# Up-projection seven-product scheme: sign of one token difference, paired gate and value combines, scratch layout and combine counts

A Trainium2 kernel in raw Bass, reviewed for correctness before it was run.

## The reference

~~~python
import math
import jax, jax.numpy as jnp
from jax import lax
import numpy as np
D_MODEL = 1024
BATCH = 1
SEQ = 512
DEPTH = 2
HEAD_DIM = 64
N_HEADS = D_MODEL // HEAD_DIM
MOBA_HEADS = N_HEADS // 4
DIL_HEADS = N_HEADS - MOBA_HEADS
SB_HEAD_DIM = 128
SB_HEADS = D_MODEL // SB_HEAD_DIM
MOBA_BLOCK = 256
MOBA_TOPK = 3
DILATED_PAIRS = ((128, 1), (512, 4), (2048, 16))
Q_BLOCK = 128
SB_GROUP_BLOCKS = 8
SB_CUM = 64
FFN_DIM = ((8 * D_MODEL // 3 + 127) // 128) * 128
CONV_WIDTH = 3
ROPE_THETA = 10000.0
LN_EPS = 1e-5
N_EVEN = (DEPTH + 1) // 2
N_ODD = DEPTH // 2
DEEPNORM_ALPHA = (2 * DEPTH) ** 0.25
DEEPNORM_BETA = (8 * DEPTH) ** -0.25
kernel_name = "hybrid_moba_dilated_stickbreak_convffn"
def layer_norm(x, g, b):
    xf = x.astype(jnp.float32)
    mu = jnp.mean(xf, axis=-1, keepdims=True)
    var = jnp.mean(jnp.square(xf - mu), axis=-1, keepdims=True)
    y = (xf - mu) * lax.rsqrt(var + LN_EPS) * g.astype(jnp.float32) + b.astype(jnp.float32)
    return y.astype(x.dtype)
def rope_tables(S):
    inv = 1.0 / (ROPE_THETA ** (jnp.arange(0, HEAD_DIM, 2, dtype=jnp.float32) / HEAD_DIM))
    ang = jnp.arange(S, dtype=jnp.float32)[:, None] * inv[None, :]
    return jnp.cos(ang), jnp.sin(ang)
def apply_rope(x, cos, sin):
    half = HEAD_DIM // 2
    c = cos.astype(x.dtype)
    s = sin.astype(x.dtype)
    x1, x2 = x[..., :half], x[..., half:]
    return jnp.concatenate([x1 * c - x2 * s, x2 * c + x1 * s], axis=-1)
def split_heads(h, w_qkv, n_heads, head_dim):
    B, S, _ = h.shape
    qkv = (h @ w_qkv).reshape(B, S, 3, n_heads, head_dim)
    qkv = qkv.transpose(2, 0, 3, 1, 4)
    return qkv[0], qkv[1], qkv[2]
def merge_heads(o):
    B, H, S, dh = o.shape
    return o.transpose(0, 2, 1, 3).reshape(B, S, H * dh)
def pad_seq(a, Sp):
    S = a.shape[2]
    return jnp.pad(a, ((0, 0), (0, 0), (0, Sp - S), (0, 0)))
def moba_attention(q, k, v):
    B, H, S, dh = q.shape
    Sp = -(-S // MOBA_BLOCK) * MOBA_BLOCK
    q, k, v = pad_seq(q, Sp), pad_seq(k, Sp), pad_seq(v, Sp)
    NB = Sp // MOBA_BLOCK
    kb = k.reshape(B, H, NB, MOBA_BLOCK, dh)
    vb = v.reshape(B, H, NB, MOBA_BLOCK, dh)
    k_sel_count = min(MOBA_TOPK, NB - 1)
    qblk_all = jnp.arange(Sp) // MOBA_BLOCK
    if k_sel_count > 0:
        kmean = jnp.mean(kb.astype(jnp.float32), axis=3).astype(k.dtype)
        gate = jnp.einsum('bhsd,bhnd->bhsn', q, kmean).astype(jnp.float32)
        past = jnp.arange(NB)[None, :] < qblk_all[:, None]
        gate = jnp.where(past, gate, -jnp.inf)
        _, sel = lax.top_k(gate, k_sel_count)
    bi = jnp.arange(B)[:, None, None, None]
    hi = jnp.arange(H)[None, :, None, None]
    def block(c):
        start = c * Q_BLOCK
        qc = lax.dynamic_slice_in_dim(q, start, Q_BLOCK, axis=2)
        pos = start + jnp.arange(Q_BLOCK)
        own = start // MOBA_BLOCK
        k_own = lax.dynamic_index_in_dim(kb, own, axis=2, keepdims=False)
        v_own = lax.dynamic_index_in_dim(vb, own, axis=2, keepdims=False)
        kpos = own * MOBA_BLOCK + jnp.arange(MOBA_BLOCK)
        s_own = jnp.einsum('bhqd,bhkd->bhqk', qc, k_own).astype(jnp.float32)
        s_own = jnp.where(kpos[None, :] <= pos[:, None], s_own, -jnp.inf)
        if k_sel_count == 0:
            p = jax.nn.softmax(s_own, axis=-1)
            return jnp.einsum('bhqk,bhkd->bhqd', p.astype(v.dtype), v_own).astype(q.dtype)
        idx = lax.dynamic_slice_in_dim(sel, start, Q_BLOCK, axis=2)
        k_g = kb[bi, hi, idx]
        v_g = vb[bi, hi, idx]
        s_sel = jnp.einsum('bhqd,bhqnkd->bhqnk', qc, k_g).astype(jnp.float32)
        valid = idx < (pos // MOBA_BLOCK)[None, None, :, None]
        s_sel = jnp.where(valid[..., None], s_sel, -jnp.inf)
        n_sel = k_sel_count * MOBA_BLOCK
        s_all = jnp.concatenate([s_sel.reshape(B, H, Q_BLOCK, n_sel), s_own], axis=-1)
        p = jax.nn.softmax(s_all, axis=-1).astype(v.dtype)
        p_sel = p[..., :n_sel].reshape(B, H, Q_BLOCK, k_sel_count, MOBA_BLOCK)
        o = (jnp.einsum('bhqnk,bhqnkd->bhqd', p_sel, v_g)
             + jnp.einsum('bhqk,bhkd->bhqd', p[..., n_sel:], v_own))
        return o.astype(q.dtype)
    out = lax.map(block, jnp.arange(Sp // Q_BLOCK))
    out = out.transpose(1, 2, 0, 3, 4).reshape(B, H, Sp, dh)
    return out[:, :, :S]
def dilated_branch(q, k, v, window, dil):
    B, H, S, dh = q.shape
    n_back = window // dil
    span = dil * Q_BLOCK
    Sp = -(-S // span) * span
    n_sub = Sp // dil
    nb = n_sub // Q_BLOCK
    def to_sub(a):
        a = pad_seq(a, Sp).reshape(B, H, n_sub, dil, dh).transpose(0, 1, 3, 2, 4)
        return a.reshape(B, H, dil, nb, Q_BLOCK, dh)
    def with_prev(a):
        prev = jnp.pad(a[:, :, :, :-1], ((0, 0), (0, 0), (0, 0), (1, 0), (0, 0), (0, 0)))
        return jnp.concatenate([prev, a], axis=4)
    qs = to_sub(q)
    ks = with_prev(to_sub(k))
    vs = with_prev(to_sub(v))
    s = jnp.einsum('bhrnqd,bhrnkd->bhrnqk', qs, ks).astype(jnp.float32)
    qi = jnp.arange(Q_BLOCK)[:, None]
    kj = jnp.arange(2 * Q_BLOCK)[None, :]
    diff = qi - kj + Q_BLOCK
    nidx = jnp.arange(nb)[:, None, None]
    mask = (diff >= 0) & (diff <= n_back) & ((nidx > 0) | (kj >= Q_BLOCK))
    s = jnp.where(mask, s, -jnp.inf)
    lse = jax.nn.logsumexp(s, axis=-1)
    p = jnp.exp(s - lse[..., None]).astype(v.dtype)
    o = jnp.einsum('bhrnqk,bhrnkd->bhrnqd', p, vs)
    o = o.reshape(B, H, dil, n_sub, dh).transpose(0, 1, 3, 2, 4).reshape(B, H, Sp, dh)[:, :, :S]
    lse = lse.reshape(B, H, dil, n_sub).transpose(0, 1, 3, 2).reshape(B, H, Sp)[:, :, :S]
    return o, lse
def dilated_attention(q, k, v):
    outs, lses = [], []
    for window, dil in DILATED_PAIRS:
        o, l = dilated_branch(q, k, v, window, dil)
        outs.append(o)
        lses.append(l)
    w = jax.nn.softmax(jnp.stack(lses, axis=0), axis=0)
    out = jnp.sum(w[..., None] * jnp.stack(outs, axis=0).astype(jnp.float32), axis=0)
    return out.astype(q.dtype)
def stick_breaking_attention(q, k, v):
    B, H, S, dh = q.shape
    Sp = -(-S // Q_BLOCK) * Q_BLOCK
    q, k, v = pad_seq(q, Sp), pad_seq(k, Sp), pad_seq(v, Sp)
    n_blk = Sp // Q_BLOCK
    ar = jnp.arange(SB_CUM)
    upper = (ar[None, :] >= ar[:, None]).astype(jnp.float32)
    outs = []
    for g0 in range(0, n_blk, SB_GROUP_BLOCKS):
        nb = min(SB_GROUP_BLOCKS, n_blk - g0)
        L = (g0 + nb) * Q_BLOCK
        kg, vg = k[:, :, :L], v[:, :, :L]
        qg = q[:, :, g0 * Q_BLOCK:L]
        kpos = jnp.arange(L)
        def block(c, qg=qg, kg=kg, vg=vg, kpos=kpos, g0=g0, L=L):
            qc = lax.dynamic_slice_in_dim(qg, c * Q_BLOCK, Q_BLOCK, axis=2)
            t = (g0 + c) * Q_BLOCK + jnp.arange(Q_BLOCK)
            z = jnp.einsum('bhqd,bhsd->bhqs', qc, kg).astype(jnp.float32)
            z = jnp.where(kpos[None, :] < t[:, None], z, -jnp.inf)
            sp = jnp.maximum(z, 0.0) + jnp.log1p(jnp.exp(-jnp.abs(z)))
            spb = sp.reshape(B, H, Q_BLOCK, L // SB_CUM, SB_CUM)
            r_in = jnp.einsum('bhqnk,jk->bhqnj', spb, upper)
            tot = r_in[..., 0]
            off = lax.cumsum(tot, axis=3, reverse=True) - tot
            r = (r_in + off[..., None]).reshape(B, H, Q_BLOCK, L)
            a = jnp.exp(z - r).astype(vg.dtype)
            return jnp.einsum('bhqs,bhsd->bhqd', a, vg).astype(q.dtype)
        outs.append(lax.map(block, jnp.arange(nb)))
    out = jnp.concatenate(outs, axis=0).transpose(1, 2, 0, 3, 4).reshape(B, H, Sp, dh)
    return out[:, :, :S]
def even_mixer(h, w_qkv, w_o, cos, sin):
    q, k, v = split_heads(h, w_qkv, N_HEADS, HEAD_DIM)
    q = apply_rope(q, cos, sin) * (HEAD_DIM ** -0.5)
    k = apply_rope(k, cos, sin)
    oa = moba_attention(q[:, :MOBA_HEADS], k[:, :MOBA_HEADS], v[:, :MOBA_HEADS])
    ob = dilated_attention(q[:, MOBA_HEADS:], k[:, MOBA_HEADS:], v[:, MOBA_HEADS:])
    o = jnp.concatenate([oa, ob], axis=1)
    return merge_heads(o) @ w_o
def odd_mixer(h, w_qkv, w_o):
    q, k, v = split_heads(h, w_qkv, SB_HEADS, SB_HEAD_DIM)
    o = stick_breaking_attention(q * (SB_HEAD_DIM ** -0.5), k, v)
    return merge_heads(o) @ w_o
def conv_ffn(h, w_up, conv_w, conv_b, w_down):
    S = h.shape[1]
    u = h @ w_up
    up = jnp.pad(u, ((0, 0), (CONV_WIDTH - 1, 0), (0, 0)))
    c = conv_b
    for j in range(CONV_WIDTH):
        c = c + conv_w[j] * up[:, j:j + S]
    g, val = c[..., :FFN_DIM], c[..., FFN_DIM:]
    return (jax.nn.silu(g) * val) @ w_down
def setup_inputs(seed: int = 0) -> dict:
    key = jax.random.key(seed)
    ks = jax.random.split(key, 20)
    D, F = D_MODEL, FFN_DIM
    sd = D ** -0.5
    def qkv_weight(k0, n):
        a, b, c = jax.random.split(k0, 3)
        wq = jax.random.normal(a, (n, D, D), jnp.float32) * sd
        wk = jax.random.normal(b, (n, D, D), jnp.float32) * sd
        wv = jax.random.normal(c, (n, D, D), jnp.float32) * sd * DEEPNORM_BETA
        return jnp.concatenate([wq, wk, wv], axis=-1)
    return {
        "x": jax.random.normal(ks[0], (BATCH, SEQ, D), jnp.float32),
        "w_qkv_ab": qkv_weight(ks[1], N_EVEN),
        "w_o_ab": jax.random.normal(ks[2], (N_EVEN, D, D), jnp.float32) * sd * DEEPNORM_BETA,
        "w_qkv_c": qkv_weight(ks[3], N_ODD),
        "w_o_c": jax.random.normal(ks[4], (N_ODD, D, D), jnp.float32) * sd * DEEPNORM_BETA,
        "ln_mix_g": 1.0 + 0.02 * jax.random.normal(ks[5], (DEPTH, D), jnp.float32),
        "ln_mix_b": 0.02 * jax.random.normal(ks[6], (DEPTH, D), jnp.float32),
        "w_up": jax.random.normal(ks[7], (DEPTH, D, 2 * F), jnp.float32) * sd * DEEPNORM_BETA,
        "conv_w": jax.random.normal(ks[8], (DEPTH, CONV_WIDTH, 2 * F), jnp.float32) * CONV_WIDTH ** -0.5,
        "conv_b": 0.01 * jax.random.normal(ks[9], (DEPTH, 2 * F), jnp.float32),
        "w_down": jax.random.normal(ks[10], (DEPTH, F, D), jnp.float32) * F ** -0.5 * DEEPNORM_BETA,
        "ln_ffn_g": 1.0 + 0.02 * jax.random.normal(ks[11], (DEPTH, D), jnp.float32),
        "ln_ffn_b": 0.02 * jax.random.normal(ks[12], (DEPTH, D), jnp.float32),
    }
def reference(x, w_qkv_ab, w_o_ab, w_qkv_c, w_o_c, ln_mix_g, ln_mix_b,
              w_up, conv_w, conv_b, w_down, ln_ffn_g, ln_ffn_b):
    cos, sin = rope_tables(x.shape[1])
    for i in range(DEPTH):
        if i % 2 == 0:
            m = even_mixer(x, w_qkv_ab[i // 2], w_o_ab[i // 2], cos, sin)
        else:
            m = odd_mixer(x, w_qkv_c[i // 2], w_o_c[i // 2])
        x = layer_norm(DEEPNORM_ALPHA * x + m.astype(x.dtype), ln_mix_g[i], ln_mix_b[i])
        f = conv_ffn(x, w_up[i], conv_w[i], conv_b[i], w_down[i])
        x = layer_norm(DEEPNORM_ALPHA * x + f.astype(x.dtype), ln_ffn_g[i], ln_ffn_b[i])
    return x
_drawn_inputs = setup_inputs
def setup_inputs(seed=0):
    import zlib
    import numpy as np
    out = dict(_drawn_inputs(seed))
    spreads = {}
    factors = {'conv_b': 29.443}
    for name, (base, spread) in spreads.items():
        noise = np.random.default_rng([zlib.crc32(name.encode()), seed]).standard_normal(out[name].shape)
        drawn = base * np.exp(spread * noise) if base else spread * noise
        out[name] = __import__('jax').numpy.asarray(drawn.astype(out[name].dtype))
    for name, factor in factors.items():
        out[name] = (out[name] * factor).astype(out[name].dtype)
    return out
~~~

## The kernel before

This version passed the check below.

Parts that the change does not touch are left out, as marked.

~~~python
from contextlib import ExitStack
from itertools import chain
import concourse.bass as bass
from concourse import mybir
F32 = mybir.dt.float32
F32R = mybir.dt.float32r
ACT = mybir.ActivationFunctionType
ALU = mybir.AluOpType
P = 128
S, D, DEPTH = 512, 1024, 2
F = ((8 * D // 3 + 127) // 128) * 128
KD = D // P
KF = F // P
NT = S // P
HALF = D // 2
NPOS = 8
ALPHA = (2 * DEPTH) ** 0.25
EPS = 1e-5
SB_SCALE = 128 ** -0.5
MOBA_SCALE = 64 ** -0.5
FORBID = 1e30
UNIT = D
N_V, N_QK, N_O, N_UP, N_DN = KD // 2, NPOS, KD // 2, KF, KF // 2
AT_V = 1
AT_QK = N_V
AT_O = AT_QK + N_QK
AT_UP = AT_O + N_O
AT_DN = AT_UP + N_UP
PER_LAYER = AT_DN + N_DN
STEPS = DEPTH * PER_LAYER
AHEAD = (AT_UP, PER_LAYER, PER_LAYER + AT_UP)
def slot(c):
    return 2 if c in AHEAD else (c - sum(a < c for a in AHEAD)) % 2
EARLY = (24, 12)
FIRST = 2
NW = KF - FIRST
Q = 4 * P
TOK = S // 2
W11, SUM_Q, SUM_2, W22, SUM_1, W12, SUM_4 = range(7)
HEADS = (W11, SUM_Q, W22, SUM_2, SUM_1, W12, SUM_4)
# ... lines 41 to 43 left out
WARM = (20, 5)
def build(nc, x_in, w_stream, ident_in, rope_in, mask_in, tri_in, conv_in, ln_in, out):
    ctx = ExitStack()
    with ctx:
        def sb(name, shape, dt=F32, stack=ctx):
            return stack.enter_context(nc.sbuf_tensor(name, shape, dt))
        def sem(name):
            return ctx.enter_context(nc.semaphore(name))
        bank = [ctx.enter_context(nc.psum_tensor(f"bank{b}", [P, 512], F32)) for b in range(8)]
# ... lines 53 to 82 left out
                masks = sb("masks", [P, 2, S], stack=ev)
                qc = sb("qc", [P, S], stack=ev)
                qs = sb("qs", [P, S], stack=ev)
                kc = sb("kc", [P, S], stack=ev)
                ks = sb("ks", [P, S], stack=ev)
                sm = sb("sm", [P, 2, 2, 4], stack=ev)
            with ExitStack() as od:
                soft = [sb(f"soft{s}", [P, S], stack=od) for s in range(2)]
                tri = sb("tri", [P, P], stack=od)
        with ExitStack() as st:
            h_all = sb("h_all", [P, KF, S], stack=st)
            cg, cv, sig = ([sb(f"{n}0", [P, S], stack=st)] for n in ("cg", "cv", "sig"))
            sb("below_second", [P, S], stack=st)
            for n, tiles in (("cg", cg), ("cv", cv), ("sig", sig)):
                tiles.append(sb(f"{n}1", [P, S], stack=st))
            first_product, with_sixth, with_seventh, with_fifth = (sb(n, [P, TOK], stack=st)
                                                                   for n in ("p1c", "uc", "dc", "wc"))
        with ExitStack() as st:
            sb("below_x_raw", [P, KF - 4, S], stack=st)
            x_raw = sb("x_raw", [P, 2, KD, P], stack=st)
        with ExitStack() as st:
            sb("below_ln", [P, KF, S], stack=st)
            ln_mul = sb("ln_mul", [P, D], stack=st)
            ln_junk = sb("ln_junk", [P, D], stack=st)
            with ExitStack() as last:
                ln_mul1 = sb("ln_mul1", [P, D], stack=last)
            w_hi.append(sb("w_hi2", [P, 2 * UNIT], F32R, stack=st))
            w_lo.append(sb("w_lo2", [P, 2 * UNIT], F32R, stack=st))
        raw_full = [sem(f"raw_full{s}") for s in range(2)]
        first_full = sem("first_full")
        hi_ready = sem("hi_ready")
        lo_ready = sem("lo_ready")
# ... lines 115 to 129 left out
            return conv[:, bass.ds((tile + l * 2 * KF) * 4 + k, 1)]
        class Phase:
            def __init__(self, tag, names):
                self.by = {n: sem(f"{tag}_{n}") for n in names.split()}
            def __getitem__(self, n):
                return self.by[n]
        N_LAST = Phase("n", "scaled shifted")
        V = [Phase(f"v{l}", "rows act dve") for l in range(DEPTH)]
        both = "q_mm q_ok k_ok s_mm p_ok t_mm tev_a tev_v v_pos pv ot_hi ot_lo "
        A = [Phase("a0", both + "q_cp k_cp q_sw k_sw q_m k_m s_rd ex rc p_ok1"),
             Phase("a1", both + "zm ab e1 ln sp sc rr")]
        N = [Phase(f"n{i}", "rows sum mean sq lv y0 va nt mulg xn") for i in range(2 * DEPTH)]
        T = [Phase(f"t{i}", "mm hi lo") for i in range(2 * DEPTH)]
        class Half(Phase):
            each = {"x": 2, "tc": 2, "ts": 8, "th": 8, "tl_v": 4, "tl_p": 4, "a6": NW, "s": 2 * NW, "hi": 7 * NW,
                    "lo_p": 5 * NW, "lo_v": 2 * NW, "p": 6 * NW, "cp": NW, "cb": 7 * NW, "g_mm": FIRST, "cg": KF, "cv": KF, "g1": KF, "gc": KF,
                    "sg": KF, "v1": KF, "vc": KF, "h": KF}
            def __init__(self, by, l):
                self.by, self.l = by, l
            def at(self, n, count):
                return self.by[n], self.l * self.each[n] + count
        both_halves = {n: sem(f"w_{n}") for n in Half.each}
        U = W = [Half(both_halves, l) for l in range(DEPTH)]
        qs_full = [sem(f"qs_full{s}") for s in range(2)]
        qs_sum = [sem(f"qs_sum{s}") for s in range(2)]
        DN = [Phase(f"d{l}", "a_hi a_lo") for l in range(DEPTH)]
        block = ctx.enter_context(nc.Block())
        def turn_bank(j, dense):
            return 4 + j % 2 if dense else 4
        def filled(c, it):
            return 16 * (c // 2 + it + 1)
# ... lines 161 to 165 left out
        def _(sp):
# ... lines 167 to 178 left out
            def load_after(c):
                l, m = (c - 2) // PER_LAYER, (c - 2) % PER_LAYER - AT_UP - FIRST
                if 0 <= m < NW:
                    sp.wait_ge(*W[l].at("lo_p", 5 * m + 5))
                else:
                    sp.wait_ge(lo_ready, 2 * whole(c - 2) + 2)
# ... lines 185 to 225 left out
        def _(pool):
            def rest(c, it=0):
                s = c % 2
                for u in range(2):
                    pool.wait_ge(hi_ready, 2 * (whole(c) + 2 * it) + u + 1)
                    part = slice(u * UNIT, (u + 1) * UNIT)
                    pool.tensor_tensor(w_lo[slot(c)][:, part], w_raw[s][:, part],
                                       w_hi[slot(c)][:, part].bitcast(F32), ALU.subtract).then_inc(lo_ready, 1)
            def rotate_q(slot, i):
                a = A[0]
                pool.wait_ge(a["q_sw"], 32 * (i + 1))
                for n, (t, tab) in enumerate(((qc, 0), (qs, 1))):
                    pool.tensor_tensor(t[:, :], t[:, :], rope[:, tab, :], ALU.mult).then_inc(a["q_m"], 1)
                pool.wait_ge(a["q_m"], 2 * i + 2)
                pool.tensor_tensor(qa[slot][:, :], qc[:, :], qs[:, :], ALU.add).then_inc(a["q_ok"], 1)
                pool.wait_ge(a["q_ok"], i + 1)
            for l in range(DEPTH):
# ... lines 243 to 267 left out
                def token_sum(j):
                    pool.wait_ge(T[2 * l + 1]["lo"], 2 * j + 2)
                    pool.tensor_tensor(x_raw[:, j, :, :], xt_hi[:, :, j * P:(j + 1) * P].bitcast(F32),
                                       xt_lo[:, :, j * P:(j + 1) * P].bitcast(F32), ALU.add).then_inc(w["x"], 1)
                def t_rest(row, j, seen):
                    part = slice(j * P, (j + 1) * P)
                    pool.wait_ge(*w.at("th", seen))
                    pool.tensor_tensor(t_lo[:, row, :, part], t_raw[:, row, :, part],
                                       t_hi[:, row, :, part].bitcast(F32), ALU.subtract).then_inc(w["tl_p"], 1)
                def add_weights(m):
                    s = m % 2
                    pool.wait_ge(qs_full[s], 2 * summed(l, m))
                    pool.dma_start(qs_raw[s][:, :, :],
                                   w_stream[b + AT_UP + FIRST + m, :, 0:4 * Q]
                                   .rearrange("p (a b q) -> p a b q", a=2, b=2)[:, :, 0, :],
                                   accum_op=ALU.add).then_inc(qs_sum[s], 16)
                def w_rest(m, e, src):
                    s, part = operand(l, e)
                    pool.wait_ge(*w.at("hi", 7 * m + HEADS.index(e) + 1))
                    pool.tensor_tensor(w_lo[s][:, part], src, w_hi[s][:, part].bitcast(F32),
                                       ALU.subtract).then_inc(w["lo_p"], 1)
                def gate(f):
                    pool.wait_ge(*u.at("sg", f + 1))
                    pool.wait_ge(*u.at("vc", f + 1))
                    pool.tensor_tensor(h_all[:, f, :], sig[f % 2][:, :], cv[f % 2][:, :],
                                       ALU.mult).then_inc(u["h"], 1)
                token_sum(0)
                token_sum(1)
# ... lines 296 to 318 left out
        def _(act):
# ... lines 320 to 333 left out
            def norm_stats(i, t):
# ... lines 335 to 342 left out
                act.activation(stat[:, t, 5:6], stat[:, t, 4:5], ACT.Exp, scale=-0.5).then_inc(n["y0"], 1)
            def values(l):
                for t in range(NT):
                    if t < NT - 1:
                        act.wait_ge(V[l]["rows"], t + 1)
                    else:
                        act.wait_ge(w_used, l * PER_LAYER + AT_QK + 1)
                    act.activation(v_all[:, t, 0:HALF], bank[2 * t][:, :], ACT.Copy).then_inc(V[l]["act"], 1)
            def turn_out(a, j, g, dense):
                act.wait_ge(a["t_mm"], g + 1)
                act.activation(probs_t[0][:, 0:j + 1, j * P:(j + 1) * P],
                               bank[turn_bank(j, dense)][:, 0:(j + 1) * P].rearrange("p (k q) -> p k q", q=P),
                               ACT.Copy).then_inc(a["tev_a"], 1)
            def out_heads(a, i, slot):
                act.wait_ge(a["pv"], i + 1)
                act.activation(a_hi[:, bass.ds(i, 1), :],
                               bank[6 + slot][:, :].rearrange("p (a q) -> p a q", a=1),
                               ACT.Copy).then_inc(a["ot_hi"], 1)
            def even_body(b, c, it, dense, before):
                a = A[0]
                i = c + 2 * it
                def exps(qi):
                    L = (qi + 1) * P
# ... lines 366 to 370 left out
                def divide(qi):
                    e = probs[1][qi % 2][:, 0:(qi + 1) * P]
                    act.wait_ge(a["rc"], 8 * i + 2 * qi + 2)
                    act.activation(e, e, ACT.Copy, scale=sm[:, 1, qi % 2, 2:3]).then_inc(a["p_ok1"], 1)
                def turned(qi):
                    act.wait_ge(a["t_mm"], 4 * i + qi + 1)
                    act.activation(probs_t[1][:, 0:qi + 1, qi * P:(qi + 1) * P],
                                   bank[5][:, 0:(qi + 1) * P].rearrange("p (k q) -> p k q", q=P),
                                   ACT.Copy).then_inc(a["tev_a"], 1)
                for qi in range(NT):
                    exps(qi)
# ... lines 382 to 392 left out
                    if qi == 2 and dense:
                        act.wait_ge(w_used, b + AT_QK + i + 2)
                        act.activation(kc[:, :], bank[1][:, :], ACT.Copy).then_inc(a["k_cp"], 1)
                turned(NT - 1)
            def odd_body(b, c, it, dense, before):
# ... lines 398 to 427 left out
                if dense:
                    act.wait_ge(w_used, b + AT_QK + i + 2)
                    act.activation(ka[(c + 1) % 2][:, :], bank[1][:, :], ACT.Copy).then_inc(a["k_ok"], 1)
                weight_part(3)
                turn_out(a, 3, 4 * i + 3, dense)
            act.dma_start(ident[:, :], ident_in).then_inc(ident_full, 16)
            act.preload_act_table_set("natural_log_exp_and_others")
            act.wait_ge(first_full, 16)
            act.activation(w_hi[0][:, 0:UNIT], w_raw[0][:, 0:UNIT], ACT.Copy).then_inc(hi_ready, 1)
            act.wait_ge(set_ready, 1)
            xt_heads(0, 0)
# ... lines 439 to 445 left out
            for l in range(DEPTH):
                b = l * PER_LAYER
                if l == 0:
                    a = A[0]
                    act.wait_ge(a["q_mm"], 1)
                    act.activation(qc[:, :], bank[0][:, :], ACT.Copy, scale=-MOBA_SCALE).then_inc(a["q_cp"], 1)
                    act.wait_ge(w_used, b + 1)
                    act.activation(kc[:, :], bank[1][:, :], ACT.Copy).then_inc(a["k_cp"], 1)
                    body = even_body
                else:
                    a = A[1]
                    act.wait_ge(a["q_mm"], 1)
                    act.activation(qa[0][:, :], bank[0][:, :], ACT.Copy, scale=SB_SCALE).then_inc(a["q_ok"], 1)
                    act.wait_ge(w_used, b + 1)
                    act.activation(ka[0][:, :], bank[1][:, :], ACT.Copy).then_inc(a["k_ok"], 1)
                    act.dma_start(tri[:, :], tri_in).then_inc(tri_full, 16)
                    body = odd_body
# ... lines 463 to 475 left out
                for i, after in ((2 * l, b + AT_O + 4), (2 * l + 1, b + PER_LAYER)):
                    if i % 2:
                        def chunk_heads(c, it=0, used=True):
# ... lines 479 to 482 left out
                            act.activation(a_hi[:, 2 * (c % 2):2 * (c % 2) + 2, :],
                                           h_all[:, bass.ds(2 * j, 2), :], ACT.Copy).then_inc(DN[l]["a_hi"], 1)
                        def gate_in(f, par):
                            act.activation(cg[par][:, :], bank[2 * par][:, :], ACT.Identity,
                                           bias=tap(l, f, 3), scale=tap(l, f, 2)).then_inc(u["cg"], 1)
                        def value_in(f, par):
                            act.activation(cv[par][:, :], bank[2 * par + 1][:, :], ACT.Identity,
                                           bias=tap(l, f + KF, 3),
                                           scale=tap(l, f + KF, 2)).then_inc(u["cv"], 1)
                        def silu(f, par):
                            act.wait_ge(*u.at("gc", f + 1))
                            act.activation(sig[par][:, :], cg[par][:, :], ACT.Silu).then_inc(u["sg"], 1)
                        def t_head(row, j, src, seen):
                            act.wait_ge(*w.at("ts", seen))
                            act.activation(t_hi[:, row, :, j * P:(j + 1) * P], src, ACT.Copy).then_inc(w["th"], 1)
                        def w_head(e, src):
                            s, part = operand(l, e)
                            act.activation(w_hi[s][:, part], src, ACT.Copy).then_inc(w["hi"], 1)
                        def freed(m, e):
                            if e == SUM_4:
                                act.wait_ge(w_used, b + AT_UP + FIRST + m)
                            else:
                                act.wait_ge(*w.at("p", 6 * (m - 1) + e + 1))
                        def keep_first(n, again=True):
                            act.wait_ge(*w.at("p", 6 * n + 1))
                            if again:
                                act.wait_ge(*w.at("cb", 7 * n - 1))
                            act.activation(first_product[:, :], bank[4][:, 0:TOK], ACT.Copy).then_inc(w["cp"], 1)
                        def value_combined(n, par):
                            act.wait_ge(*w.at("cb", 7 * n + 5))
                            act.wait_ge(*u.at("h", n + FIRST - 1))
                            value_in(n + FIRST, par)
                        def gate_combined(n, par):
                            act.wait_ge(*w.at("cb", 7 * n + 7))
                            gate_in(n + FIRST, par)
                        def up_body(c, it, first=False, again=True):
                            m, par = c + 2 * it, c % 2
                            raw, q_s = w_raw[(b + AT_UP + FIRST + c) % 2], qs_raw[par]
                            if not first:
                                keep_first(m - 1, again)
                                freed(m, W11)
                            act.wait_ge(raw_full[(b + AT_UP + FIRST + c) % 2], filled(b + AT_UP + FIRST + c, it))
                            w_head(W11, raw[:, 0:Q])
                            if first:
                                act.wait_ge(*w.at("tl_v", 4))
                            else:
                                act.wait_ge(*w.at("lo_v", 2 * m - 1))
                            act.activation(bank[6][:, :], raw[:, 0:Q], ACT.Copy).then_inc(w["a6"], 1)
                            act.wait_ge(qs_sum[par], summed(l, c, it))
                            if not first:
# ... lines 533 to 540 left out
                            if first:
                                act.wait_ge(*u.at("g_mm", 2))
                                gate_in(1, 1)
                                act.wait_ge(w_used, b + AT_UP + 2)
# ... lines 545 to 560 left out
                        for j in range(2):
                            act.wait_ge(T[i]["lo"], 2 * j + 5)
                            act.activation(t_raw[:, T3, :, j * P:(j + 1) * P],
                                           bank[4 + 2 * j][:, :].rearrange("p (k q) -> p k q", k=4),
                                           ACT.Copy).then_inc(w["tc"], 1)
                        for j in range(2):
                            part = slice(j * P, (j + 1) * P)
# ... lines 568 to 571 left out
                            t_head(T4, j, t_raw[:, T4, :, part], 4 * j + 4)
                        act.wait_ge(*u.at("g_mm", 1))
                        gate_in(0, 0)
                        act.wait_ge(w_used, b + AT_UP + 1)
# ... lines 576 to 586 left out
                        for g in range(2):
                            act.wait_ge(*w.at("p", 6 * last + 2 * g + 2))
                            part = slice(g * UNIT, (g + 1) * UNIT)
                            act.activation(w_hi[slot(down_first)][:, part], w_raw[down_first % 2][:, part],
                                           ACT.Copy).then_inc(hi_ready, 1)
                        chunk_heads(0, used=False)
                        value_combined(last, 1)
                        act.wait_ge(*w.at("lo_p", 5 * NW))
                        load_gain(i)
                        gate_combined(last, 1)
# ... lines 597 to 636 left out
        def _(dve):
            def xt_rests(i, t):
                for g in range(2):
                    dve.wait_ge(T[i]["hi"], 2 * t + g + 1)
                    part = xt_hi[:, 4 * g:4 * g + 4, t * P:(t + 1) * P]
                    dve.tensor_tensor(xt_lo[:, 4 * g:4 * g + 4, t * P:(t + 1) * P],
                                      bank[2 * t + g][:, :].rearrange("p (k q) -> p k q", k=4),
                                      part.bitcast(F32), ALU.subtract).then_inc(T[i]["lo"], 1)
            def norm_sum(i, t, halves=(0, 1)):
                n = N[i]
# ... lines 647 to 658 left out
                dve.tensor_scalar(stat[:, t, 2:3], stat[:, t, 0:1], stat[:, t, 1:2], -1.0 / D,
                                  ALU.add, ALU.mult).then_inc(n["mean"], 1)
            def norm_mul(i, t):
                n = N[i]
# ... lines 663 to 669 left out
                dve.scalar_tensor_tensor(out=product(i, t), in0=x[:, t, :], scalar=stat[:, t, 2:3],
                                         in1=gain[:, :], op0=ALU.add, op1=ALU.mult).then_inc(n["mulg"], 1)
            def norm_root(i, t):
                n = N[i]
                v, y0, w, r = (stat[:, t, k:k + 1] for k in (6, 5, 7, 8))
                dve.wait_ge(n["sq"], t + 1)
                dve.tensor_scalar(v, stat[:, t, 3:4], -4.0 / D, -4 * EPS, ALU.mult, ALU.add).then_inc(n["va"], 1)
                dve.wait_ge(n["va"], t + 1)
                dve.wait_ge(n["y0"], t + 1)
                dve.scalar_tensor_tensor(out=w, in0=y0, scalar=v, in1=y0, op0=ALU.mult,
                                         op1=ALU.mult).then_inc(n["nt"], 1)
                dve.wait_ge(n["nt"], 2 * t + 1)
                dve.scalar_tensor_tensor(out=r, in0=w, scalar=3.0, in1=y0, op0=ALU.add,
                                         op1=ALU.mult).then_inc(n["nt"], 1)
            def norm_out(i, t, parts=(slice(0, D),)):
# ... lines 685 to 687 left out
                for part in parts:
                    dve.scalar_tensor_tensor(out=x[:, t, part], in0=product(i, t)[:, part],
                                             scalar=stat[:, t, 8:9], in1=shift[:, part], op0=ALU.mult,
                                             op1=ALU.add).then_inc(n["xn"], 1)
            def norm(i):
                norm_sum(i, 0)
# ... lines 694 to 725 left out
            def rope_k_cos(a, s, i):
                dve.wait_ge(a["k_cp"], i + 1)
                dve.tensor_tensor(ka[s][:, :], kc[:, :], rope[:, 0, :], ALU.mult).then_inc(a["k_m"], 1)
            def rope_k_sin(a, s, i):
                dve.wait_ge(a["k_sw"], 32 * (i + 1))
                dve.tensor_tensor(ks[:, :], ks[:, :], rope[:, 1, :], ALU.mult).then_inc(a["k_m"], 1)
                dve.wait_ge(a["k_m"], 2 * i + 2)
                dve.tensor_tensor(ka[s][:, :], ka[s][:, :], ks[:, :], ALU.add).then_inc(a["k_ok"], 1)
            def turn_out(a, j, h, b, g):
                dve.wait_ge(a["t_mm"], g + 1)
# ... lines 736 to 738 left out
            def out_rests(a, i, par):
                dve.wait_ge(a["ot_hi"], i + 1)
                dve.tensor_tensor(a_lo[:, bass.ds(i, 1), :],
                                  bank[6 + par][:, :].rearrange("p (a q) -> p a q", a=1),
                                  a_hi[:, bass.ds(i, 1), :].bitcast(F32), ALU.subtract).then_inc(a["ot_lo"], 1)
            def even_body(c, it, dense, before, kind):
                a, i = A[0], c + 2 * it
                def bounds(qi):
                    L = (qi + 1) * P
# ... lines 748 to 753 left out
                def divide(qi):
# ... lines 755 to 759 left out
                    dve.tensor_scalar(probs[0][qi % 2][:, 0:L], probs[0][qi % 2][:, 0:L],
                                      sm[:, 0, qi % 2, 2:3], None, ALU.mult).then_inc(a["p_ok"], 1)
                for qi in range(NT):
                    bounds(qi)
# ... lines 764 to 772 left out
            def odd_body(c, it, dense, before, kind):
                a, i = A[1], c + 2 * it
                def mask_diagonal(j):
                    dve.wait_ge(a["s_mm"], 4 * i + j + 1)
                    z = bank[2 + j % 2][:, j * P:(j + 1) * P]
                    dve.tensor_tensor(z, z, tri[:, :], ALU.add).then_inc(a["zm"], 1)
                def break_stick(j):
                    g, L = 4 * i + j, (j + 1) * P
                    z, e, r = bank[2 + j % 2][:, 0:L], soft[j % 2], probs[0][j % 2]
                    dve.wait_ge(a["ln"], g + 1)
                    dve.scalar_tensor_tensor(out=e[:, 0:L], in0=z, scalar=0.0, in1=e[:, 0:L],
                                             op0=ALU.max, op1=ALU.add).then_inc(a["sp"], 1)
                    dve.wait_ge(a["sp"], g + 1)
                    back = e[:, L - 1::-1]
                    dve.tensor_tensor_scan(r[:, L - 1::-1], back, back, 0.0, ALU.add,
                                           ALU.max).then_inc(a["sc"], 1)
                    dve.wait_ge(a["sc"], g + 1)
                    dve.tensor_tensor(r[:, 0:L], z, r[:, 0:L], ALU.subtract).then_inc(a["rr"], 1)
                mask_diagonal(0)
                mask_diagonal(1)
# ... lines 793 to 812 left out
            for l in range(DEPTH):
# ... lines 814 to 836 left out
                def convolve(ps, acc, f, tile, begin, mid, end):
                    dve.wait_ge(*u.at(begin, f + 1))
                    dve.scalar_tensor_tensor(out=acc[:, 1:S], in0=ps[:, 0:S - 1],
                                             scalar=tap(l, tile, 1), in1=acc[:, 1:S],
                                             op0=ALU.mult, op1=ALU.add).then_inc(u[mid], 1)
                    dve.wait_ge(*u.at(mid, f + 1))
                    dve.scalar_tensor_tensor(out=acc[:, 2:S], in0=ps[:, 0:S - 2],
                                             scalar=tap(l, tile, 0), in1=acc[:, 2:S],
                                             op0=ALU.mult, op1=ALU.add).then_inc(u[end], 1)
                def gate_taps(f, par):
                    convolve(bank[2 * par], cg[par], f, f, "cg", "g1", "gc")
                def value_taps(f, par):
                    convolve(bank[2 * par + 1], cv[par], f, f + KF, "cv", "v1", "vc")
                def tokens_mixed(j):
                    part = slice(j * P, (j + 1) * P)
                    low, high = (bank[4 + 2 * j + g][:, :].rearrange("p (k q) -> p k q", k=4) for g in range(2))
                    dve.wait_ge(*w.at("tc", j + 1))
                    dve.tensor_tensor(t_raw[:, T3, :, part], t_raw[:, T3, :, part], high,
                                      ALU.subtract).then_inc(w["ts"], 1)
                    dve.wait_ge(*w.at("x", j + 1))
                    dve.tensor_tensor(t_raw[:, T1, :, part], x_raw[:, j, 0:4, :], low,
                                      ALU.subtract).then_inc(w["ts"], 1)
                    dve.wait_ge(*w.at("ts", 4 * j + 2))
                    dve.scalar_tensor_tensor(out=high, in0=t_raw[:, T1, :, part], scalar=-1.0, in1=high, op0=ALU.mult,
                                             op1=ALU.subtract).then_inc(w["ts"], 1)
                    dve.wait_ge(*w.at("ts", 4 * j + 3))
                    dve.tensor_tensor(t_raw[:, T4, :, part], x_raw[:, j, 4:8, :], high, ALU.add).then_inc(w["ts"], 1)
                def t_rest(row, j, src, seen):
                    part = slice(j * P, (j + 1) * P)
                    dve.wait_ge(*w.at("th", seen))
                    dve.tensor_tensor(t_lo[:, row, :, part], src[:, :, :], t_hi[:, row, :, part].bitcast(F32), ALU.subtract).then_inc(w["tl_v"], 1)
                def w_rest(m, e, src):
                    s, part = operand(l, e)
                    dve.wait_ge(*w.at("hi", 7 * m + HEADS.index(e) + 1))
                    dve.tensor_tensor(w_lo[s][:, part], src[:, :], w_hi[s][:, part].bitcast(F32),
                                      ALU.subtract).then_inc(w["lo_v"], 1)
                def combine(out, a0, a1, op):
                    dve.tensor_tensor(out, a0, a1, op).then_inc(w["cb"], 1)
                left, right = slice(0, TOK), slice(TOK, S)
                def gates_combined(n, par):
                    gates = bank[2 * par]
                    dve.wait_ge(w_used, b + AT_UP + FIRST + n + 1)
                    combine(gates[:, left], gates[:, left], first_product[:, :], ALU.add)
                    dve.wait_ge(*w.at("cb", 7 * n + 3))
                    combine(gates[:, right], gates[:, right], with_fifth[:, :], ALU.add)
                def early_products(n):
                    dve.wait_ge(*w.at("p", 6 * n + 3))
                    dve.wait_ge(*w.at("cp", n + 1))
                    combine(with_sixth[:, :], bank[5][:, right], first_product[:, :], ALU.add)
                    dve.wait_ge(*w.at("cb", 7 * n + 1))
                    combine(with_seventh[:, :], bank[5][:, left], with_sixth[:, :], ALU.subtract)
                def values_combined(n, par):
                    values = bank[2 * par + 1]
                    dve.wait_ge(*w.at("p", 6 * n + 5))
                    combine(with_fifth[:, :], values[:, right], with_sixth[:, :], ALU.add)
                    dve.wait_ge(*w.at("cb", 7 * n + 2))
                    combine(values[:, left], values[:, left], with_seventh[:, :], ALU.add)
                    combine(values[:, right], with_seventh[:, :], values[:, right], ALU.subtract)
                def second_sum(m, c):
                    dve.wait_ge(*w.at("a6", m + 1))
                    dve.tensor_tensor(bank[6][:, :], bank[6][:, :], qs_raw[c % 2][:, 1, :], ALU.add).then_inc(w["s"], 1)
                def fourth_sum(m, c):
                    dve.wait_ge(*w.at("s", 2 * m + 1))
                    dve.tensor_tensor(bank[7][:, :], bank[6][:, :], w_raw[(b + AT_UP + FIRST + c) % 2][:, Q:2 * Q],
                                      ALU.add).then_inc(w["s"], 1)
                def up_body(c, it, level=2):
                    m, par = c + 2 * it, c % 2
                    n, other = m - 1, 1 - par
                    if level > 1:
                        gates_combined(m - 2, par)
                    if level > 0:
                        value_taps(m, par)
                        gate_taps(m, par)
# ... lines 910 to 912 left out
                    if level > 0:
                        early_products(n)
                    dve.wait_ge(raw_full[(b + AT_UP + FIRST + c) % 2], filled(b + AT_UP + FIRST + c, it))
                    fourth_sum(m, c)
                    if level > 0:
                        values_combined(n, other)
                    w_rest(m, SUM_2, bank[6])
                def chunk_rests(c, it=0):
# ... lines 921 to 923 left out
                    dve.tensor_tensor(a_lo[:, k:k + 2, :], h_all[:, bass.ds(2 * j, 2), :],
                                      a_hi[:, k:k + 2, :].bitcast(F32), ALU.subtract).then_inc(DN[l]["a_lo"], 1)
                dve.wait_ge(conv_full, 16)
                tokens_mixed(0)
# ... lines 928 to 954 left out
        def _(pe):
            def turn_x(i, t):
# ... lines 957 to 963 left out
                mm.then_inc(T[i]["mm"], 1)
            def row_tiles(steps, a, first_chunk, last, rows, visits, before=None, partial=False):
                for v, (t, m, *gs) in enumerate(visits):
                    gs = gs or (0, 1)
# ... lines 968 to 994 left out
            def row_steps(*args, **kw):
                for _ in row_tiles(*args, **kw):
                    pass
            def col_unit(c, it, u, out_bank, tile_done, half=None, part=slice(None)):
                s = slot(c)
                tok = slice(0, S) if half is None else slice(half * S // 2, (half + 1) * S // 2)
# ... lines 1001 to 1159 left out
            for l in range(DEPTH):
# ... lines 1161 to 1231 left out
                                           stop=(k, v) == (3, 2))
                    mm.then_inc(w_used if e == SUM_4 else w["p"], 1)
                def up_body(c, it, first=False, again=True):
                    n, par = c + 2 * it, c % 2
                    gates, values = bank[2 * par], bank[2 * par + 1]
                    pe.wait_ge(*w.at("lo_p", 5 * n + 1))
                    if first:
                        pe.wait_ge(*w.at("tl_v", 4))
                    if again:
                        pe.wait_ge(*w.at("cp", n))
                    product(W11, x_part(low, left), bank[4][:, left])
                    pe.wait_ge(*w.at("lo_p", 5 * n + 2))
                    if first:
                        pe.wait_ge(*w.at("tl_p", 4))
                    if again:
                        pe.wait_ge(*w.at("cb", 7 * n - 5))
                    product(SUM_Q, t_part(T3), bank[5][:, left])
                    pe.wait_ge(*w.at("lo_v", 2 * n + 1))
                    product(SUM_2, t_part(T2), bank[5][:, right])
                    pe.wait_ge(*w.at("lo_p", 5 * n + 3))
                    pe.wait_ge(*u.at("vc", n + 1))
                    product(W22, t_part(T4), values[:, left])
                    pe.wait_ge(*w.at("lo_p", 5 * n + 4))
                    product(SUM_1, t_part(T1), values[:, right])
                    pe.wait_ge(*w.at("lo_p", 5 * n + 5))
                    pe.wait_ge(*u.at("gc", n + 1))
                    product(W12, x_part(high, left), gates[:, left])
                    pe.wait_ge(*w.at("lo_v", 2 * n + 2))
                    product(SUM_4, x_part(high, right), gates[:, right])
                def up_half(half, unit):
                    for _ in col_unit(b + AT_UP + 1, 0, unit, bank[2 + unit], U[l]["g_mm"], half):
# ... lines 1263 to 1266 left out
                up_body(0, 0, True, False)
                up_body(1, 0)
                with pe.Fori(1, NW // 2) as it:
                    up_body(0, it)
                    up_body(1, it)
                def down(pairs, first, last):
                    steps = [(b + AT_DN + c, it, 2 * (c % 2)) for c, it in pairs]
                    turn = turning(2 * l + 2) if last and l < DEPTH - 1 else None
                    def chunk(t, n, g):
                        if turn:
                            turn(t, n, g)
                        if first and t == 0:
                            pe.wait_ge(*u.at("vc", KF - 1))
                            pe.wait_ge(*u.at("gc", KF - 1))
                        if first and t == 2:
                            pe.wait_ge(*w.at("cb", 7 * NW - 5))
                        if first and t == 1:
                            pe.wait_ge(*u.at("vc", KF))
                            pe.wait_ge(*u.at("gc", KF))
                        if t == 0:
                            c, it = pairs[n]
                            pe.wait_ge(DN[l]["a_lo"], c + 2 * it + 1)
                    row_steps(steps, (a_hi, a_lo), first, last, N[2 * l + 1]["rows"],
                              (last_two if l < DEPTH - 1 else last_four) if last else
                              one_step[:1] + one_step[2:] + one_step[1:2] if first else one_step, chunk)
                down([(0, 0)], True, False)
                with pe.Fori(0, 4) as it:
                    down([(1, it)], False, False)
                    down([(2, it)], False, False)
                down([(9, 0), (10, 0)], False, True)
def launch_arrays(x, w_qkv_ab, w_o_ab, w_qkv_c, w_o_c, ln_mix_g, ln_mix_b,
# ... lines 1298 to 1325 left out
    rope = np.stack([np.tile(np.repeat(cos, 2, axis=0), (2, 1)), np.tile(sin, (2, 1))], axis=1)
# ... lines 1327 to 1337 left out
def kernel(**inputs):
# ... lines 1339 to 1343 left out
    args = [nc.dram_tensor(name, a.shape, F32, kind="ExternalInput").ap() for name, a in arrays.items()]
    out = nc.dram_tensor("out", (S, D), F32, kind="ExternalOutput").ap()
# ... lines 1346 to 1349 left out
~~~

## The change

The feed-forward up-projection forms each 2x2 block product with seven smaller products and combines them on the vector engine. The change flips the sign of the token difference T1, so both halves of the value bank receive the same addend with the same operation. The P1 and U4 addends for the gates sit side by side in `for_gates`, so each bank is finished by one 512-column instruction. Combines per chunk fall from seven to five, one token-mixing step becomes a plain subtract, and every wait on `cb` is renumbered.

~~~diff
--- before.py
+++ after.py
@@ -94,10 +94,10 @@
             cg, cv, sig = ([sb(f"{n}0", [P, S], stack=st)] for n in ("cg", "cv", "sig"))
             sb("below_second", [P, S], stack=st)
             for n, tiles in (("cg", cg), ("cv", cv), ("sig", sig)):
                 tiles.append(sb(f"{n}1", [P, S], stack=st))
-            first_product, with_sixth, with_seventh, with_fifth = (sb(n, [P, TOK], stack=st)
-                                                                   for n in ("p1c", "uc", "dc", "wc"))
+            for_gates = sb("for_gates", [P, 2, TOK], stack=st)
+            with_sixth, with_seventh = (sb(n, [P, TOK], stack=st) for n in ("with_sixth", "with_seventh"))
         with ExitStack() as st:
             sb("below_x_raw", [P, KF - 4, S], stack=st)
             x_raw = sb("x_raw", [P, 2, KD, P], stack=st)
         with ExitStack() as st:
@@ -141,9 +141,9 @@
         N = [Phase(f"n{i}", "rows sum mean sq lv y0 va nt mulg xn") for i in range(2 * DEPTH)]
         T = [Phase(f"t{i}", "mm hi lo") for i in range(2 * DEPTH)]
         class Half(Phase):
             each = {"x": 2, "tc": 2, "ts": 8, "th": 8, "tl_v": 4, "tl_p": 4, "a6": NW, "s": 2 * NW, "hi": 7 * NW,
-                    "lo_p": 5 * NW, "lo_v": 2 * NW, "p": 6 * NW, "cp": NW, "cb": 7 * NW, "g_mm": FIRST, "cg": KF, "cv": KF, "g1": KF, "gc": KF,
+                    "lo_p": 5 * NW, "lo_v": 2 * NW, "p": 6 * NW, "cp": NW, "cb": 5 * NW, "g_mm": FIRST, "cg": KF, "cv": KF, "g1": KF, "gc": KF,
                     "sg": KF, "v1": KF, "vc": KF, "h": KF}
             def __init__(self, by, l):
                 self.by, self.l = by, l
             def at(self, n, count):
@@ -505,16 +505,16 @@
                                 act.wait_ge(*w.at("p", 6 * (m - 1) + e + 1))
                         def keep_first(n, again=True):
                             act.wait_ge(*w.at("p", 6 * n + 1))
                             if again:
-                                act.wait_ge(*w.at("cb", 7 * n - 1))
-                            act.activation(first_product[:, :], bank[4][:, 0:TOK], ACT.Copy).then_inc(w["cp"], 1)
+                                act.wait_ge(*w.at("cb", 5 * n))
+                            act.activation(for_gates[:, 0, :], bank[4][:, 0:TOK], ACT.Copy).then_inc(w["cp"], 1)
                         def value_combined(n, par):
-                            act.wait_ge(*w.at("cb", 7 * n + 5))
+                            act.wait_ge(*w.at("cb", 5 * n + 4))
                             act.wait_ge(*u.at("h", n + FIRST - 1))
                             value_in(n + FIRST, par)
                         def gate_combined(n, par):
-                            act.wait_ge(*w.at("cb", 7 * n + 7))
+                            act.wait_ge(*w.at("cb", 5 * n + 5))
                             gate_in(n + FIRST, par)
                         def up_body(c, it, first=False, again=True):
                             m, par = c + 2 * it, c % 2
                             raw, q_s = w_raw[(b + AT_UP + FIRST + c) % 2], qs_raw[par]
@@ -853,13 +853,12 @@
                     dve.wait_ge(*w.at("tc", j + 1))
                     dve.tensor_tensor(t_raw[:, T3, :, part], t_raw[:, T3, :, part], high,
                                       ALU.subtract).then_inc(w["ts"], 1)
                     dve.wait_ge(*w.at("x", j + 1))
-                    dve.tensor_tensor(t_raw[:, T1, :, part], x_raw[:, j, 0:4, :], low,
+                    dve.tensor_tensor(t_raw[:, T1, :, part], low, x_raw[:, j, 0:4, :],
                                       ALU.subtract).then_inc(w["ts"], 1)
                     dve.wait_ge(*w.at("ts", 4 * j + 2))
-                    dve.scalar_tensor_tensor(out=high, in0=t_raw[:, T1, :, part], scalar=-1.0, in1=high, op0=ALU.mult,
-                                             op1=ALU.subtract).then_inc(w["ts"], 1)
+                    dve.tensor_tensor(high, t_raw[:, T1, :, part], high, ALU.subtract).then_inc(w["ts"], 1)
                     dve.wait_ge(*w.at("ts", 4 * j + 3))
                     dve.tensor_tensor(t_raw[:, T4, :, part], x_raw[:, j, 4:8, :], high, ALU.add).then_inc(w["ts"], 1)
                 def t_rest(row, j, src, seen):
                     part = slice(j * P, (j + 1) * P)
@@ -873,26 +872,25 @@
                 def combine(out, a0, a1, op):
                     dve.tensor_tensor(out, a0, a1, op).then_inc(w["cb"], 1)
                 left, right = slice(0, TOK), slice(TOK, S)
                 def gates_combined(n, par):
-                    gates = bank[2 * par]
                     dve.wait_ge(w_used, b + AT_UP + FIRST + n + 1)
-                    combine(gates[:, left], gates[:, left], first_product[:, :], ALU.add)
-                    dve.wait_ge(*w.at("cb", 7 * n + 3))
-                    combine(gates[:, right], gates[:, right], with_fifth[:, :], ALU.add)
+                    dve.wait_ge(*w.at("cb", 5 * n + 3))
+                    both = bank[2 * par][:, :].rearrange("p (a q) -> p a q", a=2)
+                    combine(both, both, for_gates[:, :, :], ALU.add)
                 def early_products(n):
                     dve.wait_ge(*w.at("p", 6 * n + 3))
                     dve.wait_ge(*w.at("cp", n + 1))
-                    combine(with_sixth[:, :], bank[5][:, right], first_product[:, :], ALU.add)
-                    dve.wait_ge(*w.at("cb", 7 * n + 1))
+                    combine(with_sixth[:, :], bank[5][:, right], for_gates[:, 0, :], ALU.add)
+                    dve.wait_ge(*w.at("cb", 5 * n + 1))
                     combine(with_seventh[:, :], bank[5][:, left], with_sixth[:, :], ALU.subtract)
                 def values_combined(n, par):
                     values = bank[2 * par + 1]
                     dve.wait_ge(*w.at("p", 6 * n + 5))
-                    combine(with_fifth[:, :], values[:, right], with_sixth[:, :], ALU.add)
-                    dve.wait_ge(*w.at("cb", 7 * n + 2))
-                    combine(values[:, left], values[:, left], with_seventh[:, :], ALU.add)
-                    combine(values[:, right], with_seventh[:, :], values[:, right], ALU.subtract)
+                    combine(for_gates[:, 1, :], with_sixth[:, :], values[:, right], ALU.subtract)
+                    dve.wait_ge(*w.at("cb", 5 * n + 2))
+                    both = values[:, :].rearrange("p (a q) -> p a q", a=2)
+                    combine(both, both, with_seventh[:, None, :].broadcast_to([P, 2, TOK]), ALU.add)
                 def second_sum(m, c):
                     dve.wait_ge(*w.at("a6", m + 1))
                     dve.tensor_tensor(bank[6][:, :], bank[6][:, :], qs_raw[c % 2][:, 1, :], ALU.add).then_inc(w["s"], 1)
                 def fourth_sum(m, c):
@@ -1243,9 +1241,9 @@
                     pe.wait_ge(*w.at("lo_p", 5 * n + 2))
                     if first:
                         pe.wait_ge(*w.at("tl_p", 4))
                     if again:
-                        pe.wait_ge(*w.at("cb", 7 * n - 5))
+                        pe.wait_ge(*w.at("cb", 5 * n - 3))
                     product(SUM_Q, t_part(T3), bank[5][:, left])
                     pe.wait_ge(*w.at("lo_v", 2 * n + 1))
                     product(SUM_2, t_part(T2), bank[5][:, right])
                     pe.wait_ge(*w.at("lo_p", 5 * n + 3))
@@ -1278,9 +1276,9 @@
                         if first and t == 0:
                             pe.wait_ge(*u.at("vc", KF - 1))
                             pe.wait_ge(*u.at("gc", KF - 1))
                         if first and t == 2:
-                            pe.wait_ge(*w.at("cb", 7 * NW - 5))
+                            pe.wait_ge(*w.at("cb", 5 * NW - 3))
                         if first and t == 1:
                             pe.wait_ge(*u.at("vc", KF))
                             pe.wait_ge(*u.at("gc", KF))
                         if t == 0:
~~~

## The check

The check is the build for the chip, then a run in the instruction-level simulator with its race detector on. The run must end, and the outputs must be finite and agree with the reference within bounds. The ways it can end:

A. it passes
B. a data race: two accesses to the same memory (SBUF, PSUM or DRAM) that nothing orders, a PSUM bank conflict among them
C. a semaphore race: a wait that different increments can meet, or an increment or clear that is not ordered with a wait and can change what the wait sees
D. deadlock or hang: instructions wait on each other for ever, whether the build finds the cycle, the simulator stops, or the run times out
E. NaN or inf turns up in an output or on the way
F. wrong values: finite, but they differ from the reference by more than the check allows
G. a read of memory that was never written or still holds another tile's data, or an access out of bounds
H. the build refuses the kernel: no space, an operand or instruction that the hardware rules do not allow, or a check of the builder such as low-precision accumulation
I. the chip stops the program with an error

## The review, before the run

**Algebra.** Call the transposed tokens B11 (low, left), B12 (low, right), B21 and B22.
- `tokens_mixed` used to store T1 as B11−B12. It now stores B12−B11.
- `high` was −(B11−B12)−B22. It is now (B12−B11)−B22, the same value, so T2 and T4 do not move.
- Only the `SUM_1` product in `values[:, right]` changes sign, from P5 to −P5.
- The fifth sum was `values right + with_sixth`. It is now `with_sixth − values right`, still U2+P5.
- Values right was `with_seventh − P5`. It is now `−P5 + with_seventh`. Values left is unchanged.
- Gates left gets P1 from `for_gates[:, 0]` and gates right gets U4 from `for_gates[:, 1]`, matching the column order of the bank.

**`cb` counts.** DVE order per chunk n is `early_products(n)`, `values_combined(n)`, then `gates_combined(n)` at the head of body n+2. The increments are:
- 5n+1 sixth
- 5n+2 seventh
- 5n+3 `for_gates[:, 1]`
- 5n+4 values
- 5n+5 gates

That is five per chunk, and `"cb": 5 * NW` gives 100 per layer with NW = 20. Each wait on ACT and PE checked:
- `keep_first` overwrites `for_gates[:, 0]`, last read by gates(n−1) at 5(n−1)+5 = 5n. It waits `5 * n`; n = 0 skips through `again=False`.
- `value_combined` waits 5n+4 and `gate_combined` waits 5n+5. Both are exact.
- PE refills bank 5 after `5 * n - 3` = 5(n−1)+2, its last reader. For n = 1 that is 2.
- `down` waits `5 * NW - 3` = 97 = 5·19+2. The `cp` wait ahead of the sixth combine also covers bank 4.

**Same-engine hazards on DVE.**
- Gates wait 5n+3 before reading `for_gates[:, 1]`. `cp` n+1 was already awaited in `early_products`.
- Values wait 5n+2 before reading `with_seventh`.
- Rewriting `with_sixth`, `with_seventh` and `for_gates[:, 1]` comes after `gate_taps`. That waits on `cg`, which ACT raises only after `cb` 5n+5 of the earlier chunk.
- `values[:, right]` is read at 5n+3 and overwritten at 5n+4 with no covering wait. This write after read on one in-order engine existed before (read at 7n+3, write at 7n+5) and passed.

**PSUM.**
- Values are touched after `p` 6n+5, so both of their products are finished. Gates are touched after `w_used`, which follows both gate products on PE.
- ACT reads either bank only after the combine. No bank gains a concurrent user.
- Each DVE instruction has one PSUM input. The Trainium skill's "PSUM — Partial Sum Buffer" says a second PSUM input would read as zeros. `low − x_raw`, `t_raw − high`, `with_sixth − values` and both paired adds all respect this.

**Deadlock.** The `keep_first` wait moves from the left gate combine to the single paired one. That still needs only `w_used` for n−1, plus a `cb` value raised earlier on the same engine. No new dependency edge enters the cycle ACT → PE → DVE.

**Memory.**
- Total scratch is unchanged at four TOK columns.
- Counting in S-sized units, `for_gates` is at 29–30 and the other two at 30–31. Assuming stack allocation, these overlie `w_hi2` (26–30) and `w_lo2` (30–34).
- At the start of the up phase the first scratch writes follow `w_used` for the two ahead chunks, or `p` and `cp`. PE has finished slot 2 by then.
- At the end, ACT has waited on 5·19+5 in `gate_combined(last, 1)`, after every scratch read, before any shown later use.
- `for_gates[:, 0]` and `[:, 1]` are disjoint bytes, both written before the paired read.

**Shapes.** `rearrange("p (a q) -> p a q", a=2)` turns 512 columns into [P, 2, 256], matching `for_gates`. The broadcast has step 0 in the middle dimension of an input only, which is a legal element step.

**Numerics.** Only signs and operand order change. The hi/lo split is symmetric in sign.

**Least trusted place.** `with_seventh[:, None, :].broadcast_to([P, 2, TOK])` is the only new access-pattern form, and nothing shown proves the builder accepts it. After that comes a stale multiple of 7 on `cb` in code that is not shown.

Chances: A 86, B 3, C 1, D 2, E 0.5, F 2, G 0.5, H 4.5, I 0.5.

Forecast: A.

## The result

The version failed with a data race.

~~~text
RaceCondition: Single-core race (core 0)
WRITE(bank1) without proper synchronization with prior op READ(bank1) which is DVE instruction #436, but this WRITE is only synchronized with DVE instructions through #434.
Prior Instruction I-3975 : DVE TensorTensor wait:S[w_p]>=5 out=[dt.float32@for_gates_set+256:[[512, 128], [1, 256]]] in=[dt.float32@with_sixth_set:[[256, 128], [1, 256]], dt.float32@bank1_set+256:[[512, 128], [1, 256]]] op=AluOpType.subtract  update:S[w_cb]++1
Current Instruction I-3977 : DVE TensorTensor wait:S[w_cb]>=2 out=[dt.float32@bank1_set:[[512, 128], [1, 512]]] in=[dt.float32@bank1_set:[[512, 128], [1, 512]], dt.float32@with_seventh_set:[[256, 128], [0, 2], [1, 256]]] op=AluOpType.add  update:S[w_cb]++1
~~~

## The repair

A later version passed the same check. Against the failing version:

~~~diff
--- before.py
+++ after.py
@@ -881,19 +881,19 @@
                     dve.wait_ge(*w.at("p", 6 * n + 3))
                     dve.wait_ge(*w.at("cp", n + 1))
                     combine(with_sixth[:, :], bank[5][:, right], for_gates[:, 0, :], ALU.add)
                     dve.wait_ge(*w.at("cb", 5 * n + 1))
                     combine(with_seventh[:, :], bank[5][:, left], with_sixth[:, :], ALU.subtract)
                 def values_combined(n, par):
                     values = bank[2 * par + 1]
                     dve.wait_ge(*w.at("p", 6 * n + 5))
                     combine(for_gates[:, 1, :], with_sixth[:, :], values[:, right], ALU.subtract)
-                    dve.wait_ge(*w.at("cb", 5 * n + 2))
+                    dve.wait_ge(*w.at("cb", 5 * n + 3))
                     both = values[:, :].rearrange("p (a q) -> p a q", a=2)
                     combine(both, both, with_seventh[:, None, :].broadcast_to([P, 2, TOK]), ALU.add)
                 def second_sum(m, c):
                     dve.wait_ge(*w.at("a6", m + 1))
                     dve.tensor_tensor(bank[6][:, :], bank[6][:, :], qs_raw[c % 2][:, 1, :], ALU.add).then_inc(w["s"], 1)
                 def fourth_sum(m, c):
                     dve.wait_ge(*w.at("s", 2 * m + 1))
                     dve.tensor_tensor(bank[7][:, :], bank[6][:, :], w_raw[(b + AT_UP + FIRST + c) % 2][:, Q:2 * Q],
                                       ALU.add).then_inc(w["s"], 1)
~~~

## Why

**The fault.** It lies in `values_combined`. Three lines matter:

- `combine(for_gates[:, 1, :], with_sixth[:, :], values[:, right], ALU.subtract)` reads columns 256–511 of the value bank. It raises `cb` to 5n+3.
- `dve.wait_ge(*w.at("cb", 5 * n + 2))` reaches only as far as `with_seventh`, one operand of the next step.
- `combine(both, both, with_seventh[:, None, :].broadcast_to([P, 2, TOK]), ALU.add)` writes all 512 columns of that bank, so it overwrites what the first line reads.

No wait on the first line's own increment stands between the read and the write. They are two consecutive vector instructions.

**The message, counted.** The prior instruction waits for `w_p` >= 5 = 6·0+5, and the current one for `w_cb` >= 2 = 5·0+2. This is therefore n = 0 of layer 0. In `up_body` n = m−1, so m = 1, `par` is 1 and `other` is 0, and the bank is `bank[2 * 0 + 1]`, which is `bank1`.

In code order the body issues the `with_seventh` combine, then `fourth_sum`, then the `for_gates[:, 1, :]` combine, then the paired add. With the reader as #436, `fourth_sum` is #435 and `with_seventh` is #434. A wait for `cb` >= 2 proves `with_seventh` complete and nothing later. That is the printed "only synchronized with DVE instructions through #434".

The outputs and inputs agree: the reader takes `bank1_set+256` for 256 columns, and the writer covers `bank1_set` for 512.

**Why the earlier version passed.** It had the same read at 7n+3 and the same loose wait at 7n+2. The next instruction (7n+4) wrote only `values[:, left]`, which shares no bytes with that read. The write to `values[:, right]` came one instruction later, at 7n+5.

Merging the two halves moved the conflicting write from two places after the read to the place directly after it. The old left write in the same bank passed, so sharing a bank was not what drew the objection; the overlapping columns were.

What made the old right-half write acceptable is not settled by the two outcomes. The checker's rule is not printed.

**The repair.** One line changes: the wait becomes `5 * n + 3`. In the code shown, `cb` is raised only by `combine`, on the vector engine. The count 5n+3 therefore needs the reader's own completion increment, and the write waits for it.

The same wait also covers `with_seventh` at 5n+2. This supplies the missing order rather than hiding the access from the checker. It cannot block, because the reader precedes it on the same engine and needs nothing from the writer.

**What had no part.** The repair keeps everything else:

- the flipped sign of T1 and the new subtract into `high`
- the five-per-chunk renumbering
- the `for_gates` layout
- the broadcast operand
- the paired gate add

The repaired version passed the check with all of them.

**Not settled.** The run stopped at the first race, so it does not show whether the failing version would have given correct values.

## On a chip

Harm on a chip is neither shown nor ruled out; the version was not run there. The Trainium skill's "VectorE: DVE Perf Modes" describes the next vector instruction as waiting until the pipe has emptied, which would place the overwrite after the read. The same page says that a next instruction which is not held starts earlier. By its model an instruction without pointer scalars in front of it is held when an operand starts in another quadrant than the last one in that memory; the tensors here span all 128 partitions, so by that model this write is not held. The page also says that the gap is no substitute for a semaphore in a read after write, and it gives no measurement for a write after read.

## The review in hindsight

The review found the exact pair and closed it wrongly: "This write after read on one in-order engine existed before (read at 7n+3, write at 7n+5) and passed." Its own numbers showed a difference. The old pair was two increments apart, with the left-half write between them. The new pair, which it listed as "read at 5n+3 and overwritten at 5n+4", is adjacent.

It assumed that the earlier pass carried over to the new pair, and that in-order issue is enough for the checker. The removed lines show what had changed. The old instruction directly after the read wrote `values[:, left]`, disjoint from it, while the new one writes the whole bank. Asking what the wait at 5n+2 proves about increment 5n+3 gives the answer: nothing.

It then named the broadcast as the least trusted place and put only 3 on a data race. The repaired version passes with that broadcast, so the doubt belonged on the unwaited write after read. The algebra was sound, and nothing in the renumbered counts had to change in the repair apart from the one wait.

## What to carry to other kernels

When two instructions are merged into one, list again every byte the merged one writes and find the earlier readers of each, on the same engine too. Check that the waits in front reach those readers' increments, not only the increment of the operand's producer. A loose wait that passed in an earlier version is no evidence that the two accesses are ordered.
